# A change to a kernel

A Trainium2 kernel in raw Bass. Each change is traced through the code before it is run; then its result is given, and at the end why.

## The inputs

From the reference program:

~~~python
D_MODEL = 1024
BATCH = 1
SEQ = 1024
DEPTH = 1
GDN_HEADS = 4
GDN_DK = 128
GDN_DV = 128
GDN_CONV = 4
GDN_CHUNK = 64
HG_HEADS = 4
HG_DF = 128
HG_DI = 128
HG_CHUNK = 16
N_BRANCH = 2
NORM_EPS = 1e-6
GDN_QK = GDN_HEADS * GDN_DK
GDN_V = GDN_HEADS * GDN_DV
HG_F = HG_HEADS * HG_DF
HG_I = HG_HEADS * HG_DI
SPLIT_SIZES = [2 * GDN_QK + GDN_V,
               GDN_HEADS,
               GDN_HEADS,
               GDN_V,
               HG_F,
               HG_F,
               HG_I,
               HG_I,
               N_BRANCH * D_MODEL]
IN_COLS = sum(SPLIT_SIZES)
SPLIT_IDX = [int(v) for v in np.cumsum(SPLIT_SIZES)[:-1]]
kernel_name = "hybrid_gdn_hgrn2_gated_merge"
_drawn_inputs = setup_inputs
def setup_inputs(seed: int = 0) -> dict:
    key = jax.random.key(seed)
    ks = jax.random.split(key, 12)
    f32 = jnp.float32
    x = jax.random.normal(ks[0], (BATCH, SEQ, D_MODEL), f32)
    norm_w = 1.0 + 0.02 * jax.random.normal(ks[1], (DEPTH, D_MODEL), f32)
    w_in = jax.random.normal(ks[2], (DEPTH, D_MODEL, IN_COLS), f32) * D_MODEL ** -0.5
    conv_w = jax.random.normal(ks[3], (DEPTH, GDN_CONV, 2 * GDN_QK + GDN_V), f32) * GDN_CONV ** -0.5
    a_log = jnp.log(jax.random.uniform(ks[4], (DEPTH, GDN_HEADS), f32, 1.0, 16.0))
    dt = jnp.exp(jax.random.uniform(ks[5], (DEPTH, GDN_HEADS), f32, np.log(1e-3), np.log(1e-1)))
    dt_bias = dt + jnp.log(-jnp.expm1(-dt))
    gdn_norm_w = 1.0 + 0.02 * jax.random.normal(ks[6], (DEPTH, GDN_DV), f32)
    hg_lb_logits = 0.1 * jax.random.normal(ks[7], (DEPTH, HG_F), f32)
    hg_norm_w = 1.0 + 0.02 * jax.random.normal(ks[8], (DEPTH, HG_DI), f32)
    w_branch = jax.random.normal(ks[9], (DEPTH, N_BRANCH, GDN_V, D_MODEL), f32) * GDN_V ** -0.5
    w_out = jax.random.normal(ks[10], (DEPTH, D_MODEL, D_MODEL), f32) * D_MODEL ** -0.5
    final_norm_w = 1.0 + 0.02 * jax.random.normal(ks[11], (D_MODEL,), f32)
    return {"x": x, "norm_w": norm_w, "w_in": w_in, "conv_w": conv_w, "a_log": a_log,
            "dt_bias": dt_bias, "gdn_norm_w": gdn_norm_w, "hg_lb_logits": hg_lb_logits,
            "hg_norm_w": hg_norm_w, "w_branch": w_branch, "w_out": w_out,
            "final_norm_w": final_norm_w}
def setup_inputs(seed=0):
    import zlib
    import numpy as np
    out = dict(_drawn_inputs(seed))
    spreads = {}
    factors = {'norm_w': 3.095, 'gdn_norm_w': 8.0, 'hg_norm_w': 8.0, 'final_norm_w': 2.827}
    for name, (base, spread) in spreads.items():
        noise = np.random.default_rng([zlib.crc32(name.encode()), seed]).standard_normal(out[name].shape)
        drawn = base * np.exp(spread * noise) if base else spread * noise
        out[name] = __import__('jax').numpy.asarray(drawn.astype(out[name].dtype))
    for name, factor in factors.items():
        out[name] = (out[name] * factor).astype(out[name].dtype)
    return out
~~~

## The kernel

This version passes the check below. Parts that the changes do not touch are left out, as marked.

~~~python
from contextlib import ExitStack
import concourse.bass as bass
from concourse import mybir
F32 = mybir.dt.float32
F32R = mybir.dt.float32r
I32 = mybir.dt.int32
ALU = mybir.AluOpType
ACT = mybir.ActivationFunctionType
P = 128
TOK = 1024
DM = 1024
NT = TOK // P
KS = DM // P
H = 4
HALF = 512
EPS = 1e-6
LV = 7
QSCALE = float(P) ** -0.5
MM = 3 * KS
S_AB, S_QKV, S_HQF, S_HI, S_ZA, S_ZB, S_MERGE = 0, 1, 13, 21, 25, 29, 33
S_OUT = S_MERGE + 3 * KS
# ... lines 22 to 30 left out
ALL_GROUPS = first_group(S_OUT)
def bass_hybrid_gdn_hgrn2(nc, xT, xtok, w_tiles, params, fnorm, consts, out):
    with ExitStack() as ctx:
# ... lines 34 to 36 left out
            def sb(name, shape, dt=F32):
                size = 4
                for n in shape[1:]:
                    size *= n
                t = place(name, shape, dt, top[0])
                top[0] += (size + 31) // 32 * 32
                return t
# ... lines 44 to 47 left out
        sb = stack(top)
        xhi = sb("xhi", [P, KS, TOK], F32R)
        xlo = sb("xlo", [P, KS, TOK], F32R)
# ... lines 51 to 57 left out
        ones = sb("ones", [P, P])
        prm = sb("prm", [P, 64])
        gb_col = sb("gb_col", [P, NT, 2, H])
        col = sb("col", [P, 64])
        ident, tri, pair_mask = cst[:, 0:P], cst[:, P:2 * P], cst[:, 2 * P:3 * P]
        inv_mask = cst[:, 3 * P:3 * P + (LV - 1) * 64].rearrange("p (l n) -> p l n", n=64)
        hg_mask = cst[:, 3 * P + (LV - 1) * 64:].rearrange("p (l n) -> p l n", n=64)
        nw, cw = prm[:, 0:KS], prm[:, 8:56].rearrange("p (c j) -> p c j", j=4)
        gnw, hnw, lbl = prm[:, 56:57], prm[:, 57:58], prm[:, 58:62]
        alog, dtb = prm[0:H, 62:63], prm[0:H, 63:64]
        eps, one = col[:, 0:1], col[:, 1:2]
        nega = col[0:H, 2:3]
        lb, omlb, lbe = col[:, 4:8], col[:, 8:12], col[:, 16:20]
        gcs, gle, kdc = col[:, 12:16], col[:, 16:20], col[:, 20:24]
# ... lines 72 to 74 left out
        X = place("X", [P, 9, 3 * HALF], F32, arena)
        xraw = place("xraw", [P, KS, TOK], F32, arena)
        work = arena + 56 * 1024
        w1 = [work]
# ... lines 79 to 84 stand in the diff
        ab1 = sb("ab1", [H, TOK])
        ab2 = sb("ab2", [H, TOK])
# ... lines 87 to 99 stand in the diff
        vnew = sb("vnew", [P, H, P])
        S = sb("S", [P, H, P])
        U = [sb(f"U{i}", [P, H, P]) for i in range(1, LV)]
        w3 = [work]
        sb = stack(w3)
# ... lines 105 to 111 stand in the diff
        FF = [sb(f"FF{i}", [P, H, P]) for i in range(2)]
        TOT = sb("TOT", [P, H * P])
        HA = sb("HA", [P, H, P])
        kdt = sb("kdt", [P, H, P])
        HS = sb("HS", [P, H, P])
# ... lines 117 to 122 left out
        merged = [place(f"merged{d}", [P, TOK], F32, mat[d]) for d in range(KS)]
# ... lines 124 to 131 left out
        B = [ctx.enter_context(nc.psum_tensor(f"bank{i}", [P, HALF], F32)) for i in range(8)]
# ... lines 133 to 136 left out
        x_sq, x_hi, x_lo, sq_added = sem("x_sq"), sem("x_hi"), sem("x_lo"), sem("sq_added")
# ... lines 138 to 140 left out
        acc_out = [sem("acc_out0"), sem("acc_out1")]
# ... lines 142 to 144 left out
        tap_done, conv_done, silu_done = sem("tap_done"), sem("conv_done"), sem("silu_done")
        ab_row, ab_act, gb_row, gb_turned = sem("ab_row"), sem("ab_act"), sem("gb_row"), sem("gb_turned")
        sq_done, ssq_done, rs_done, qk_norm = sem("sq_done"), sem("ssq_done"), sem("rs_done"), sem("qk_norm")
        gcum_done, gcs_out, dif_done, kv_turned, att_done = (
            sem("gcum_done"), sem("gcs_out"), sem("dif_done"), sem("kv_turned"), sem("att_done"))
        dec_done, egr_done, kdc_done, v_out = sem("dec_done"), sem("egr_done"), sem("kdc_done"), sem("v_out")
# ... lines 151 to 155 left out
        kd_ready = sem("kd_ready")
        ks_done, x0_done, tx_done, vn_done = sem("ks_done"), sem("x0_done"), sem("tx_done"), sem("vn_done")
        o_done, su_done, s_ready, oa_out = sem("o_done"), sem("su_done"), sem("s_ready"), sem("oa_out")
        hi_turned, hi_out = sem("hi_turned"), sem("hi_out")
        o_sq, o_ss, o_rs, o_nrm = sem("o_sq"), sem("o_ss"), sem("o_rs"), sem("o_nrm")
# ... lines 161 to 168 left out
        m_hi, m_lo = sem("m_hi"), sem("m_lo")
        out_done, h_res, h_rs, h_out = sem("out_done"), sem("h_res"), sem("h_rs"), sem("h_out")
# ... lines 171 to 187 left out
        def totals(lv, t, g=None):
# ... lines 189 to 205 left out
        def leave(eng):
            eng.drain().then_inc(phase, 1)
        def enter(eng, n):
            eng.wait_ge(phase, 4 * n)
# ... lines 210 to 244 left out
        def _(pe):
            def gemm(s, n0=0, n1=2 * MM):
                for n in range(n0, n1):
                    half, m = divmod(n, MM)
                    k, term = divmod(m, 3)
                    g = first_group(s) + half
                    if n == 0:
                        pe.wait_ge(w_hi, s + 1)
                        pe.wait_ge(w_lo, s + 1)
                    if m == 0 and s > S_QKV:
                        pe.wait_ge(acc_out[g % 2], g // 2)
                    w = wlo if term == 2 else whi
                    x = xlo if term == 1 else xhi
                    mm = nc.tensor.matmul(B[g % 2][:], w[s % RING][:, k, :], x[:, k, HALF * half:HALF * (half + 1)],
                                          start=(m == 0), stop=(m == MM - 1))
                    if m == MM - 1:
                        mm.then_inc(acc_done, 1)
            def square_sums(src, banks):
# ... lines 263 to 268 stand in the diff
            for k in range(KS):
                pe.wait_ge(x_hi, k + 1)
# ... lines 271 to 281 left out
            for half in range(2):
                pe.wait_ge(sq_added, KS - 1 + half)
                nc.tensor.matmul(B[2 + half][:], ones[:], sqa[:, HALF * half:HALF * (half + 1)],
                                 start=True, stop=True).then_inc(ss_done, 1)
            gemm(S_QKV, 12)
# ... lines 287 to 292 stand in the diff
                    for t in range(NT):
                        mm = nc.tensor.transpose(B[4][:, 64 * t:64 * (t + 1)], gb[:, P * t:P * (t + 1)],
                                                 ident[0:64, 0:64])
                    mm.then_inc(gb_turned, 1)
            leave(pe)
            fed = [0] * NT
            def fill(t, n, upto=2 * MM):
# ... lines 300 to 322 stand in the diff
                for h in range(H):
                    mm = nc.tensor.matmul(B[3][:, P * h:P * (h + 1)], TT[:, h, :], X0[:, P * h:P * (h + 1)],
                                          start=True, stop=True)
                mm.then_inc(tx_done, 1)
            def outputs(t):
                pe.wait_ge(vn_done, t + 1)
                if t < NT - 1:
                    pe.wait_ge(egr_done, t + 2)
# ... lines 331 to 335 left out
                mm.then_inc(o_done, 1)
                for h in range(H):
# ... lines 338 to 348 stand in the diff
                if t:
                    new_values(t - 1)
                pe.wait_ge(qk_norm, t + 1)
                for h in range(H):
                    both = X[:, t + 1, 0:2 * HALF].rearrange("p (g h n) -> p g h n", g=2, h=H)[:, :, h, :]
                    mm = nc.tensor.matmul(B[6 + h // 2][:, 256 * (h % 2):256 * (h % 2 + 1)],
# ... lines 355 to 360 stand in the diff
                mm.then_inc(kv_turned, 1)
                fill(t, 3)
# ... lines 363 to 371 left out
                for lv in range(1, LV):
# ... lines 373 to 413 left out
                    if lv == 4:
                        pe.wait_ge(kg_done, 2 * (t + 1))
                        pe.wait_ge(s_ready, t + 1)
                        if last:
                            pe.wait_ge(kd_ready, t + 1)
                        else:
                            pe.wait_ge(rs_done, 2 * (t + 2))
# ... lines 421 to 424 left out
                fill(t, 2 * MM, upto)
            fill(NT - 1, 2)
            new_values(NT - 1)
            fill(NT - 1, 6)
# ... lines 429 to 441 stand in the diff
                    if turn_hi:
# ... lines 443 to 454 left out
            for t in range(NT):
                fed = [MM * (t % 2) + (12 if t == 0 else 0)]
                def fill(n):
                    n = min(n, MM * (t % 2 + 1) - fed[0])
                    gemm(S_ZA + t // 2, fed[0], fed[0] + n)
                    fed[0] += n
# ... lines 461 to 503 left out
                mm.then_inc(hs_done, 1)
# ... lines 505 to 515 stand in the diff
                gemm(S_MERGE + 3 * d + 1)
                s = S_MERGE + 3 * d + 2
# ... lines 518 to 522 left out
                for half in range(2):
                    part = slice(HALF * half, HALF * (half + 1))
                    for br in range(2):
                        g = first_group(s) + 2 * half + br
                        pe.wait_ge(acc_out[g % 2], g // 2)
# ... lines 528 to 535 left out
            def out_product(t, k, e, last):
                hi, lo = wout(k)
                for term in range(3):
                    m = xlo if term == 1 else xhi
                    w = lo if term == 2 else hi
                    mm = nc.tensor.matmul(B[t][:], m[:, k, P * t:P * (t + 1)], w[:, HALF * e:HALF * (e + 1)],
# ... lines 542 to 558 stand in the diff
            if s < S_OUT + RING:
                return whi[s % RING][:], wlo[s % RING][:]
            k = s - S_OUT
            cut = "p (k n) -> p k n"
            return wohi[:, k, :].rearrange(cut, k=KS), wolo[:, k, :].rearrange(cut, k=KS)
        def split_waits(eng, s):
            eng.wait_ge(s_w[s % 2], 16 * (s // 2 + 1))
            if s >= S_OUT + RING:
                eng.wait_ge(acc_done, ALL_GROUPS)
# ... lines 568 to 570 left out
        def _(act):
            def link(ins, n=[0]):
                n[0] += 1
                ins.then_inc(astep, 1)
                act.wait_ge(astep, n[0])
            def split_hi(s):
                split_waits(act, s)
                nc.scalar.activation(split_target(s)[0], wraw[s % 2][:], ACT.Identity).then_inc(w_hi, 1)
# ... lines 579 to 582 left out
            for k in range(KS):
                act.wait_ge(s_x[k], 16)
                nc.scalar.activation(xhi[:, k, :], xraw[:, k, :], ACT.Identity, scale=nw[:, k:k + 1]).then_inc(x_hi, 1)
                if k >= 2:
                    act.wait_ge(sq_added, k - 1)
                nc.scalar.activation(sqx[k % 2][:], xraw[:, k, :], ACT.Square).then_inc(x_sq, 1)
            split_hi(1)
            for half in range(2):
                act.wait_ge(ss_done, half + 1)
                part = rms[:, HALF * half:HALF * (half + 1)]
                link(nc.scalar.activation(part, B[2 + half][:], ACT.Ln, bias=eps, scale=1.0 / DM))
                nc.scalar.activation(part, part, ACT.Exp, scale=-0.5).then_inc(rms_done, 1)
# ... lines 595 to 605 stand in the diff
                c = s - S_QKV
                dst = X[:, 4 * half + 1:4 * half + 5, P * c:P * (c + 1)]
                nc.scalar.activation(dst, conv[half][:].rearrange("p (t n) -> p t n", n=P),
                                     ACT.Silu).then_inc(silu_done, 1)
            for u in range(2 * (S_HQF - S_QKV)):
                c, half = divmod(u, 2)
                out_of_bank(act, 2 * S_QKV + u)
                if u >= 2:
# ... lines 614 to 650 stand in the diff
                    nc.scalar.activation(vtok[:], B[4][:], ACT.Identity).then_inc(v_out, 1)
                if t:
                    act.wait_ge(o_done, t)
                    nc.scalar.activation(X[:, t - 1, 2 * HALF:3 * HALF], B[5][:], ACT.Identity).then_inc(oa_out, 1)
# ... lines 655 to 659 left out
                for lv in range(1, LV - 1 if t < NT else 1):
# ... lines 661 to 663 left out
                    if lv == 1 and t < NT - 1:
                        norm(t + 1, 0)
                    if lv == 3:
                        split_hi(S_HQF + t + 2)
                    if lv == 4 and t < NT - 1:
# ... lines 669 to 688 stand in the diff
                    hi_copy(u - 1)
            hi_copy(NT - 1)
            leave(act)
            enter(act, 3)
# ... lines 693 to 695 left out
            def forget(t):
# ... lines 697 to 699 left out
                nc.scalar.activation(KR[t % 2][:], tile, ACT.Sigmoid, scale=-1.0).then_inc(hf_sig, 1)
                nc.scalar.activation(FF[t % 2][:], tile, ACT.Sigmoid).then_inc(hf_sig, 1)
            forget(0)
            for t in range(NT):
# ... lines 704 to 712 left out
                nc.scalar.activation(X[:, 0:4, P * t:P * (t + 1)], B[6][:].rearrange("p (h n) -> p h n", n=P),
                                     ACT.Identity).then_inc(ob_out, 1)
# ... lines 715 to 726 stand in the diff
                nc.scalar.activation(yhi[0][:, h, :].rearrange("p (t n) -> p t n", n=P),
                                     X[:, 0:NT, 2 * HALF + P * h:2 * HALF + P * (h + 1)], ACT.Identity).then_inc(y_hi, 1)
            act.wait_ge(y_lo, H)
            for h in range(H):
                nc.scalar.activation(yhi[1][:, h, :], X[:, h, 0:TOK], ACT.Identity).then_inc(y_hi, 1)
            for d in range(KS):
                for r in range(2):
                    for half in range(2):
# ... lines 735 to 751 stand in the diff
                act.wait_ge(h_res, NT + t + 1)
                link(nc.scalar.activation(scr[:], hres[t][:], ACT.Square, accum_out=ssh[:, t, 0:1]))
                link(nc.scalar.activation(rh[:, t:t + 1], ssh[:, t, 0:1], ACT.Ln, bias=eps, scale=1.0 / DM))
                nc.scalar.activation(rh[:, t:t + 1], rh[:, t:t + 1], ACT.Exp, scale=-0.5).then_inc(h_rs, 1)
        @block.gpsimd
        def _(pool):
            def split_lo(s):
                split_waits(pool, s)
                pool.wait_ge(w_hi, s + 1)
                hi, lo = split_target(s)
                nc.gpsimd.tensor_tensor(lo, wraw[s % 2][:], hi.bitcast(F32), ALU.subtract).then_inc(w_lo, 1)
            nc.gpsimd.memset(ones[:], 1.0)
            nc.gpsimd.memset(one, 1.0)
            nc.gpsimd.memset(eps, EPS).then_inc(setup, 1)
            for s in range(S_HQF + 2):
# ... lines 767 to 780 stand in the diff
                for i in (1, 0):
                    part = X[:, t + 1, HALF * i:HALF * (i + 1)]
                    nc.gpsimd.tensor_tensor(part, part, egr[t % 2][:].rearrange("p h n -> p (h n)"),
                                            ALU.mult).then_inc(kg_done, 1)
# ... lines 785 to 813 left out
            for t in range(NT):
                pool.wait_ge(hf_f, t + 1)
                for lv in range(LV):
# ... lines 817 to 819 left out
                    for g in range(2):
                        pool.wait_ge(hl_psum, hlevel(t, lv, g))
                        k_even = blocks(KR[t % 2][:, pair(g), :], s)[:, :, 0, :]
                        nc.gpsimd.tensor_tensor(k_even, k_even,
                                                totals(lv, t, g)[:, :, 1:2].broadcast_to([P, 128 // s, s]),
                                                ALU.mult).then_inc(k_upd, 1)
                    if lv == 2 and t < NT - 1:
                        complement(t + 1)
                if t % 2:
                    split_lo(S_ZA + t // 2 + 2)
                if t:
                    z_apply(t - 1)
# ... lines 832 to 841 stand in the diff
                split_lo(s)
        @block.vector
        def _(dve):
            V = nc.vector
            steps = [0]
            def link(ins):
                steps[0] += 1
                ins.then_inc(dstep, 1)
                dve.wait_ge(dstep, steps[0])
            def take(g, dst, rows_=P):
                dve.wait_ge(acc_done, g + 1)
                half = g % 2
                r = rms[0:rows_, HALF * half:HALF * (half + 1)]
                b = B[half + (4 if g < 2 else 0)][0:rows_, :]
                if len(dst.shape) == 3:
                    r, b = (a.rearrange("p (t n) -> p t n", n=P) for a in (r, b))
                V.tensor_tensor(dst, b, r, ALU.mult).then_inc(acc_out[half], 1)
# ... lines 859 to 879 left out
            def decays(n):
                if n == 0:
                    dve.wait_ge(acc_out[0], 1)
                    dve.wait_ge(acc_out[1], 1)
                    V.tensor_scalar(ab1[:], ab[0:H, :], dtb, 0.0, ALU.add, ALU.max)
                    link(V.tensor_scalar(ab2[:], ab[0:H, :], dtb, None, ALU.add))
                    link(V.tensor_scalar(gb[0:H, :], ab2[:], -1.0, None, ALU.mult))
                    V.tensor_tensor(ab2[:], ab2[:], gb[0:H, :], ALU.min).then_inc(ab_row, 1)
                elif n == 1:
                    dve.wait_ge(ab_act, 1)
                    link(V.tensor_scalar(nega, nega, -1.0, None, ALU.mult))
                    dve.wait_ge(ab_act, 3)
                    link(V.tensor_tensor(ab1[:], ab1[:], ab2[:], ALU.add))
                    V.tensor_scalar(gb[0:H, :], ab1[:], nega, None, ALU.mult).then_inc(gb_row, 1)
                elif n == 2:
                    dve.wait_ge(ab_act, 4)
                    link(V.tensor_scalar(ab[32:32 + H, :], ab[32:32 + H, :], 1.0, None, ALU.add))
                    V.reciprocal(gb[32:32 + H, :], ab[32:32 + H, :]).then_inc(gb_row, 1)
                elif n == 3:
                    link(V.reciprocal(lb, lbe))
                    link(V.tensor_tensor(lbe, lbe, lb, ALU.mult))
                    link(V.tensor_tensor(lb, lbe, lbe, ALU.subtract))
                    V.tensor_scalar(omlb, lb, -1.0, 1.0, ALU.mult, ALU.add)
                elif n == 8:
# ... lines 904 to 927 stand in the diff
                V.scalar_tensor_tensor(out=q, in0=q, scalar=QSCALE, in1=sq[:, 0, :], op0=ALU.mult,
                                       op1=ALU.mult).then_inc(qk_norm, 1)
            def norm_k(t):
                dve.wait_ge(rs_done, 2 * t + 1)
                k = X[:, t + 1, HALF:2 * HALF]
                V.tensor_tensor(k, k, sq[:, 1, :], ALU.mult)
            def differences(t, heads, last):
                dve.wait_ge(gcum_done, t + 1)
                if not last:
                    V.tensor_copy(gcs, B[3][:, 0:H]).then_inc(gcs_out, 1)
                    dve.wait_ge(gcs_out, t + 1)
                for h in heads:
                    V.tensor_scalar(dec[t % 2][:, h, :], B[5][:, P * h:P * (h + 1)], gcs[:, h:h + 1], 0.0,
                                    ALU.subtract, ALU.min)
# ... lines 942 to 947 stand in the diff
                                ALU.mult).then_inc(vn_done, 1)
            def new_state(t):
                dve.wait_ge(su_done, t + 1)
                for h in range(H):
# ... lines 952 to 961 stand in the diff
                dve.wait_ge(att_done, t + 1)
                dve.wait_ge(decm_done, t + 1)
                for h in range(H):
                    ins = V.scalar_tensor_tensor(out=AT[:, h, :],
# ... lines 966 to 970 left out
                V.tensor_tensor(TT[:], TT[:], ident[:, None, :].broadcast_to([P, H, P]), ALU.add).then_inc(tt_first, 1)
                if t:
                    dve.wait_ge(o_done, t)
                for i in range(2):
                    ins = V.tensor_tensor(QK[:, 2 * i:2 * i + 2, :],
                                          B[6 + i][:].rearrange("p (h n) -> p h n", n=2 * P)[:, :, 0:P],
                                          dec[t % 2][:, 2 * i:2 * i + 2, :], ALU.mult)
                ins.then_inc(qk_ready, 1)
# ... lines 979 to 981 left out
                dve.wait_ge(kdc_done, t + 1)
                V.tensor_tensor(kdec[:], B[2][:].rearrange("p (h n) -> p h n", n=P), by_head(kdc),
# ... lines 984 to 989 stand in the diff
                                        B[6 + g][:, 0:128].rearrange("p (h b s) -> p h b s", h=2, s=s),
                                        mask(inv_mask[:, lv - 1, :], s), ALU.mult).then_inc(u_ready, 1)
                    for g in range(2):
# ... lines 993 to 997 left out
                        V.tensor_tensor(part, packed(B[6 + g][:, 128:256], s), part, ALU.add).then_inc(t_ready, 1)
# ... lines 999 to 1008 left out
                    if lv == 5:
                        dve.wait_ge(ks_done, t + 1)
                        dve.wait_ge(v_out, t + 1)
                        V.tensor_tensor(X0[:], vtok[:], B[2][:], ALU.subtract).then_inc(x0_done, 1)
# ... lines 1013 to 1019 left out
            for u in range(NT):
                if u >= 2:
                    dve.wait_ge(hi_turned, u - 1)
# ... lines 1023 to 1029 stand in the diff
            def take_z(u):
                if u >= 2:
                    dve.wait_ge(z_y, u - 1)
                take(2 * S_ZA + u, zr[u % 2][:])
            def forget(t, part):
                f = FF[t % 2]
                if part == 0:
                    dve.wait_ge(hf_sig, 2 * (t + 1))
                    V.tensor_tensor(f[:], f[:], by_head(omlb), ALU.mult).then_inc(hf_f0, 1)
                elif part == 1:
                    dve.wait_ge(hf_f0, t + 1)
                    V.tensor_tensor(f[:], f[:], by_head(lb), ALU.add).then_inc(hf_f, 1)
                else:
# ... lines 1043 to 1045 left out
                    V.tensor_tensor(QP[t % 2][:], X[:, 0:H, P * t:P * (t + 1)], f[:], ALU.mult).then_inc(qf_done, 1)
            def new_hstate(t):
                dve.wait_ge(hs_done, t + 1)
                for h in range(H):
                    ins = V.scalar_tensor_tensor(out=HS[:, h, :], in0=HS[:, h, :], scalar=TOT[:, 504 + h:505 + h],
# ... lines 1051 to 1089 left out
            take_z(NT - 1)
            leave(dve)
# ... lines 1092 to 1101 stand in the diff
                dve.wait_ge(y_hi, H * br + h + 1)
                if br:
                    y, cut = X[:, h, 0:TOK], "p n -> p n"
                    hi, lo = yhi[br][:, h, :], ylo[br][:, h, :]
                else:
# ... lines 1107 to 1112 stand in the diff
            for h in range(H):
# ... lines 1114 to 1120 left out
            for d in range(KS):
                for r in range(2):
                    for half in range(2):
                        if d:
                            dve.wait_ge(m_done, 2 * d)
                        if d or r:
# ... lines 1127 to 1137 stand in the diff
                        g = first_group(S_MERGE + 3 * d + 2) + 2 * half + br
                        dve.wait_ge(acc_done, g + 1)
                        V.tensor_tensor(gate[:, part], B[g % 2][:], gate[:, part], ALU.mult).then_inc(acc_out[g % 2], 1)
# ... lines 1141 to 1154 stand in the diff
                        if t == 0:
                            dve.wait_ge(s_fn, 16)
                        dve.wait_ge(h_rs, t + 1)
                        V.scalar_tensor_tensor(out=hres[t][:], in0=hres[t][:], scalar=rh[:, t:t + 1], in1=fnw[:],
                                               op0=ALU.mult, op1=ALU.mult).then_inc(h_out, 1)
# ... lines 1160 to 1163 left out
    for lv in range(LV):
# ... lines 1165 to 1211 left out
~~~

## The check

Each version is built for the chip and then run in the instruction-level simulator with its race detector on. The run must end, and the outputs must be finite and agree with the reference within bounds. A version can fail by a data race, a semaphore race, a deadlock, NaN or inf, wrong values, a read of memory that it has not written, or a refusal by the build. The simulator fills memory that was never written with NaN and refuses most reads of bytes that still belong to an earlier tile.

## Change 1, to the kernel above

~~~diff
--- before.py
+++ after.py
@@ -79,6 +79,7 @@
         sb = stack(w1)
         pre = sb("pre", [P, 3 + TOK])
         conv = [sb(f"conv{i}", [P, HALF]) for i in range(2)]
+        qkv_end = w1[0]
         sqx = [sb(f"sqx{i}", [P, TOK]) for i in range(2)]
         sqa = sb("sqa", [P, TOK])
         ab = sb("ab", [64, TOK])
@@ -87,13 +88,14 @@
         gb = sb("gb", [64, TOK])
         w2 = [work]
         sb = stack(w2)
-        sq = sb("sq", [P, 2, HALF])
-        dec = [sb(f"dec{i}", [P, H, P]) for i in range(2)]
-        egr = [sb(f"egr{i}", [P, H, P]) for i in range(2)]
         kdec = sb("kdec", [P, H, P])
         vtok = sb("vtok", [P, HALF])
         AT = sb("AT", [P, H, P])
         QK = sb("QK", [P, H, P])
+        w2[0] = max(w2[0], qkv_end)
+        sq = sb("sq", [P, 2, HALF])
+        dec = [sb(f"dec{i}", [P, H, P]) for i in range(2)]
+        egr = [sb(f"egr{i}", [P, H, P]) for i in range(2)]
         T = sb("T", [P, H, P])
         TT = sb("TT", [P, H, P])
         X0 = sb("X0", [P, HALF])
@@ -105,7 +107,7 @@
         hitok = sb("hitok", [P, NT, H, P])
         w3b = [w3[0]]
         hst = [sb(f"hst{i}", [P, HALF]) for i in range(2)]
-        nrm = sb("nrm", [P, HALF])
+        nrm = [sb(f"nrm{i}", [P, HALF]) for i in range(4)]
         sb = stack(w3b)
         QP = [sb(f"QP{i}", [P, H, P]) for i in range(2)]
         KR = [sb(f"KR{i}", [P, H, P]) for i in range(2)]
@@ -263,6 +265,25 @@
                 for i, b in enumerate(banks):
                     mm = nc.tensor.matmul(B[b][:], ones[:], src[:, i, :], start=True, stop=True)
                 return mm
+            def norm_sums(t):
+                pe.wait_ge(sq_done, t + 1)
+                if t:
+                    pe.wait_ge(kd_ready, t)
+                    pe.wait_ge(v_out, t)
+                else:
+                    pe.wait_ge(gb_turned, 2)
+                nc.tensor.matmul(B[4][:], ones[:], sq[:, 1, :], start=True, stop=True).then_inc(ssq_done, 1)
+                nc.tensor.matmul(B[2][:], ones[:], sq[:, 0, :], start=True, stop=True).then_inc(ssq_done, 1)
+            def decay_sums(t):
+                if t:
+                    pe.wait_ge(s_ready, t)
+                if t >= 2:
+                    pe.wait_ge(oa_out, t - 1)
+                nc.tensor.matmul(B[3][:, 0:H], tri, gb_col[:, t, 0, :], start=True, stop=True)
+                for h in range(H):
+                    mm = nc.tensor.matmul(B[5][:, P * h:P * (h + 1)],
+                                          gb_col[:, t, 0, h:h + 1].broadcast_to([P, P]), tri, start=True, stop=True)
+                mm.then_inc(gcum_done, 1)
             pe.wait_ge(setup, 1)
             pe.wait_ge(w_hi, 1)
             pe.wait_ge(w_lo, 1)
@@ -287,6 +308,9 @@
             for s in range(S_QKV + 1, S_HQF):
                 for half in range(2):
                     gemm(s, MM * half, MM * (half + 1))
+                    if s == S_QKV + 2 * H + 2 and half == 0:
+                        norm_sums(0)
+                        decay_sums(0)
                 if s == 4:
                     pe.wait_ge(gb_row, 2)
                     pe.wait_ge(s_cst, 16)
@@ -300,23 +324,6 @@
                 n = min(n, upto - fed[t])
                 gemm(S_HQF + t, fed[t], fed[t] + n)
                 fed[t] += n
-            def norm_sums(t):
-                pe.wait_ge(sq_done, t + 1)
-                if t:
-                    pe.wait_ge(kd_ready, t)
-                    pe.wait_ge(v_out, t)
-                nc.tensor.matmul(B[4][:], ones[:], sq[:, 1, :], start=True, stop=True).then_inc(ssq_done, 1)
-                nc.tensor.matmul(B[2][:], ones[:], sq[:, 0, :], start=True, stop=True).then_inc(ssq_done, 1)
-            def decay_sums(t):
-                if t:
-                    pe.wait_ge(s_ready, t)
-                if t >= 2:
-                    pe.wait_ge(oa_out, t - 1)
-                nc.tensor.matmul(B[3][:, 0:H], tri, gb_col[:, t, 0, :], start=True, stop=True)
-                for h in range(H):
-                    mm = nc.tensor.matmul(B[5][:, P * h:P * (h + 1)],
-                                          gb_col[:, t, 0, h:h + 1].broadcast_to([P, P]), tri, start=True, stop=True)
-                mm.then_inc(gcum_done, 1)
             def new_values(t):
                 pe.wait_ge(x0_done, t + 1)
                 pe.wait_ge(t_ready, level(t, LV - 1, 1))
@@ -338,11 +345,7 @@
                     mm = nc.tensor.matmul(B[3][:, P * h:P * (h + 1)], kdec[:, h, :], vnew[:, h, :],
                                           start=True, stop=True)
                 mm.then_inc(su_done, 1)
-            fill(0, 10)
-            norm_sums(0)
-            pe.wait_ge(gb_turned, 2)
-            decay_sums(0)
-            fill(0, 10)
+            fill(0, 6)
             for t in range(NT):
                 last = t == NT - 1
                 upto = 2 * MM - (14 if last else 0)
@@ -355,6 +358,8 @@
                                           qkv(t)[:, H + h, :], both, start=True, stop=True)
                 mm.then_inc(att_done, 1)
                 pe.wait_ge(dif_done, t + 1)
+                if t == 0:
+                    pe.wait_ge(silu_done, 2 * (S_HQF - S_QKV))
                 for i, b in ((1, 2), (2, 4)):
                     for h in range(H):
                         mm = nc.tensor.transpose(B[b][:, P * h:P * (h + 1)], qkv(t)[:, H * i + h, :], ident)
@@ -429,13 +434,13 @@
             outputs(NT - 1)
             fill(NT - 1, 2 * MM)
             leave(pe)
+            def output_squares(n):
+                pe.wait_ge(o_sq, n + 1)
+                nc.tensor.matmul(B[4 + n % 4][:], ones[:], nrm[n % 4][:], start=True, stop=True).then_inc(o_ss, 1)
             for u in range(NT):
-                gemm(S_HI + u // 2, MM * (u % 2), MM * (u % 2) + 12)
-                pe.wait_ge(o_sq, u + 1)
-                if u:
-                    pe.wait_ge(o_nrm, u)
-                nc.tensor.matmul(B[3][:], ones[:], nrm[:], start=True, stop=True).then_inc(o_ss, 1)
-                gemm(S_HI + u // 2, MM * (u % 2) + 12, MM * (u % 2) + 24)
+                gemm(S_HI + u // 2, MM * (u % 2), MM * (u % 2) + 20)
+                output_squares(u)
+                gemm(S_HI + u // 2, MM * (u % 2) + 20, MM * (u % 2) + 24)
                 if u >= 1:
                     turn_hi = u - 1
                     out_of_bank(pe, 2 * S_HI + turn_hi)
@@ -505,11 +510,12 @@
                 fill(24)
             leave(pe)
             for u in range(NT):
-                gemm(S_ZB + u // 2, MM * (u % 2), MM * (u % 2) + 12)
-                pe.wait_ge(o_sq, NT + u + 1)
-                pe.wait_ge(o_nrm, NT + u)
-                nc.tensor.matmul(B[3][:], ones[:], nrm[:], start=True, stop=True).then_inc(o_ss, 1)
-                gemm(S_ZB + u // 2, MM * (u % 2) + 12, MM * (u % 2) + 24)
+                gemm(S_ZB + u // 2, MM * (u % 2), MM * (u % 2) + 20)
+                if u < 4:
+                    output_squares(NT + 2 * u)
+                gemm(S_ZB + u // 2, MM * (u % 2) + 20, MM * (u % 2) + 24)
+                if u < 4:
+                    output_squares(NT + 2 * u + 1)
             leave(pe)
             for d in range(KS):
                 gemm(S_MERGE + 3 * d)
@@ -542,17 +548,17 @@
                                           start=(k == 0 and term == 0), stop=(k == KS - 1 and term == 2))
                 if last:
                     mm.then_inc(out_done, 1)
-            pe.wait_ge(acc_out[0], ALL_GROUPS // 2)
-            pe.wait_ge(acc_out[1], ALL_GROUPS // 2)
             for k in range(KS):
                 pe.wait_ge(m_hi, k + 1)
                 pe.wait_ge(m_lo, k + 1)
                 pe.wait_ge(w_hi, S_OUT + k + 1)
                 pe.wait_ge(w_lo, S_OUT + k + 1)
-                for t in range(NT):
+                for t in (*range(2, NT), 0, 1):
+                    if k == 0 and t < 2:
+                        pe.wait_ge(acc_out[t], ALL_GROUPS // 2)
                     out_product(t, k, 0, k == KS - 1)
             for t in range(NT):
-                pe.wait_ge(h_res, t + 1)
+                pe.wait_ge(h_res, (t - 2) % NT + 1)
                 for k in range(KS):
                     out_product(t, k, 1, k == KS - 1)
         def split_target(s):
@@ -595,11 +601,21 @@
             nc.scalar.activation(nega, alog, ACT.Exp).then_inc(ab_act, 1)
             act.wait_ge(ab_row, 1)
             nc.scalar.activation(lbe, lbe, ACT.Exp).then_inc(ab_act, 1)
-            act.wait_ge(ab_row, 2)
-            link(nc.scalar.activation(ab2[:], ab2[:], ACT.Exp))
-            nc.scalar.activation(ab2[:], ab2[:], ACT.Ln, bias=one[0:H]).then_inc(ab_act, 1)
-            nc.scalar.activation(ab[32:32 + H, :], ab[32:32 + H, :], ACT.Exp, scale=-1.0).then_inc(ab_act, 1)
             split_hi(2)
+            def squares(t):
+                if t:
+                    act.wait_ge(qk_norm, t)
+                nc.scalar.activation(sq[:].rearrange("p g n -> p (g n)"), X[:, t + 1, 0:2 * HALF],
+                                     ACT.Square).then_inc(sq_done, 1)
+            def norm(t, i):
+                act.wait_ge(ssq_done, 2 * (t + 1) - i)
+                link(nc.scalar.activation(sq[:, i, :], B[2 + 2 * i][:], ACT.Ln, bias=eps))
+                nc.scalar.activation(sq[:, i, :], sq[:, i, :], ACT.Exp, scale=-0.5).then_inc(rs_done, 1)
+            def decays(t):
+                act.wait_ge(dif_done, t + 1)
+                nc.scalar.activation(dec[t % 2][:], dec[t % 2][:], ACT.Exp).then_inc(dec_done, 1)
+                nc.scalar.activation(egr[t % 2][:].rearrange("p h n -> p (h n)"), B[5][:], ACT.Exp).then_inc(egr_done, 1)
+                nc.scalar.activation(kdc, gle, ACT.Exp).then_inc(kdc_done, 1)
             def silu(u):
                 s, half = S_QKV + u // 2, u % 2
                 act.wait_ge(conv_done, u + 1)
@@ -614,37 +630,33 @@
                     act.wait_ge(silu_done, u - 1)
                 nc.scalar.activation(conv[half][:], pre[:, HALF * half:HALF * (half + 1)], ACT.Identity,
                                      scale=cw[:, c, 0:1]).then_inc(tap_done, 1)
+                if u == 1:
+                    act.wait_ge(ab_row, 2)
+                    link(nc.scalar.activation(ab2[:], ab2[:], ACT.Exp))
+                    nc.scalar.activation(ab2[:], ab2[:], ACT.Ln, bias=one[0:H]).then_inc(ab_act, 1)
+                    nc.scalar.activation(ab[32:32 + H, :], ab[32:32 + H, :], ACT.Exp, scale=-1.0).then_inc(ab_act, 1)
                 if u:
                     silu(u - 1)
                 if half:
                     split_hi(S_QKV + c + 2)
+                if u == 2 * H * 2 + 3:
+                    act.wait_ge(silu_done, 2 * H * 2)
+                    act.wait_ge(sq_added, KS)
+                    squares(0)
+                elif u == 2 * H * 2 + 4:
+                    norm(0, 1)
+                    norm(0, 0)
+                elif u == 2 * H * 2 + 6:
+                    decays(0)
             silu(2 * (S_HQF - S_QKV) - 1)
             leave(act)
             enter(act, 1)
             nc.scalar.preload_act_table_set("natural_log_exp_and_others")
-            def squares(t):
-                if t:
-                    act.wait_ge(qk_norm, t)
-                nc.scalar.activation(sq[:].rearrange("p g n -> p (g n)"), X[:, t + 1, 0:2 * HALF],
-                                     ACT.Square).then_inc(sq_done, 1)
-            def norm(t, i):
-                act.wait_ge(ssq_done, 2 * (t + 1) - i)
-                link(nc.scalar.activation(sq[:, i, :], B[2 + 2 * i][:], ACT.Ln, bias=eps))
-                nc.scalar.activation(sq[:, i, :], sq[:, i, :], ACT.Exp, scale=-0.5).then_inc(rs_done, 1)
             def turned_t(t, lv):
                 for g in range(2):
                     act.wait_ge(tt_psum, turned(t, lv, g))
                     nc.scalar.activation(TT[:, pair(g), :].rearrange("p h n -> p (h n)"), B[3 + g][:, 0:256],
                                          ACT.Identity).then_inc(tt_ready, 1)
-            def decays(t):
-                act.wait_ge(dif_done, t + 1)
-                nc.scalar.activation(dec[t % 2][:], dec[t % 2][:], ACT.Exp).then_inc(dec_done, 1)
-                nc.scalar.activation(egr[t % 2][:].rearrange("p h n -> p (h n)"), B[5][:], ACT.Exp).then_inc(egr_done, 1)
-                nc.scalar.activation(kdc, gle, ACT.Exp).then_inc(kdc_done, 1)
-            squares(0)
-            norm(0, 1)
-            norm(0, 0)
-            decays(0)
             for t in range(NT + 1):
                 if t < NT:
                     act.wait_ge(kv_turned, t + 1)
@@ -669,20 +681,28 @@
                         decays(t + 1)
             leave(act)
             enter(act, 2)
-            def out_squares(u, src):
-                if u:
-                    act.wait_ge(o_nrm, u)
-                nc.scalar.activation(nrm[:].rearrange("p (a b) -> p a b", b=P), src, ACT.Square).then_inc(o_sq, 1)
-                act.wait_ge(o_ss, u + 1)
-                link(nc.scalar.activation(nrm[:], B[3][:], ACT.Ln, bias=eps, scale=1.0 / P))
-                nc.scalar.activation(nrm[:], nrm[:], ACT.Exp, scale=-0.5).then_inc(o_rs, 1)
+            def out_squares(n):
+                if n >= 4:
+                    act.wait_ge(o_nrm, n - 3)
+                u = n - NT
+                src = X[:, n, 2 * HALF:3 * HALF] if n < NT else X[:, u // 2, HALF * (u % 2):HALF * (u % 2 + 1)]
+                nc.scalar.activation(nrm[n % 4][:], src, ACT.Square).then_inc(o_sq, 1)
+            def out_rms(n):
+                act.wait_ge(o_ss, n + 1)
+                r = nrm[n % 4][:]
+                link(nc.scalar.activation(r, B[4 + n % 4][:], ACT.Ln, bias=eps, scale=1.0 / P))
+                nc.scalar.activation(r, r, ACT.Exp, scale=-0.5).then_inc(o_rs, 1)
             def hi_copy(u):
                 act.wait_ge(hi_turned, u + 1)
                 c, half = divmod(u, 2)
                 nc.scalar.activation(hitok[:, 4 * half:4 * half + 4, c, :],
                                      B[2][:].rearrange("p (t n) -> p t n", n=P), ACT.Identity).then_inc(hi_out, 1)
+            for n in range(2):
+                out_squares(n)
             for u in range(NT):
-                out_squares(u, X[:, u, 2 * HALF:3 * HALF].rearrange("p (a b) -> p a b", b=P))
+                out_rms(u)
+                if u + 2 < NT:
+                    out_squares(u + 2)
                 if u % 2:
                     split_hi(S_HI + u // 2 + 2)
                 if u:
@@ -715,12 +735,19 @@
             z_gate(NT - 1)
             leave(act)
             enter(act, 4)
+            nc.scalar.preload_act_table_set("natural_log_exp_and_others")
+            for n in range(2):
+                out_squares(NT + n)
+            for n in range(NT):
+                out_rms(NT + n)
+                if n + 2 < NT:
+                    out_squares(NT + n + 2)
+                if n % 4 == 3:
+                    split_hi(S_ZB + n // 4 + 2)
             for u in range(NT):
-                nc.scalar.preload_act_table_set("natural_log_exp_and_others")
-                out_squares(NT + u, X[:, u // 2, HALF * (u % 2):HALF * (u % 2 + 1)].rearrange("p (a b) -> p a b", b=P))
-                if u % 2:
-                    split_hi(S_ZB + u // 2 + 2)
                 z_gate(NT + u)
+                if u in (3, 5):
+                    split_hi(S_ZB + u // 2 + 3)
             leave(act)
             enter(act, 5)
             for h in range(H):
@@ -735,17 +762,16 @@
                         out_of_bank(act, first_group(S_MERGE + 3 * d + r) + half)
                         buf = (gateb if r else merged[d])[:, HALF * half:HALF * (half + 1)]
                         nc.scalar.activation(buf, buf, ACT.Sigmoid).then_inc(g_sig, 1)
-                    if d < KS - 1 or r == 0:
-                        split_hi(S_MERGE + 3 * d + r + 2)
+                    split_hi(S_MERGE + 3 * d + r + 2)
                 if d < KS - 1:
                     split_hi(S_MERGE + 3 * d + 4)
             act.wait_ge(acc_done, first_group(S_OUT - 1))
             for k in range(KS):
                 act.wait_ge(m_done, 2 * (k + 1))
                 nc.scalar.activation(xhi[:, k, :], merged[k][:], ACT.Identity).then_inc(m_hi, 1)
-                if k == KS - 2:
-                    split_hi(S_OUT)
-            for k in range(1, KS):
+                if k == 3:
+                    split_hi(S_OUT + 1)
+            for k in range(2, KS):
                 split_hi(S_OUT + k)
             nc.scalar.preload_act_table_set("natural_log_exp_and_others")
             for t in range(NT):
@@ -767,14 +793,14 @@
                 split_lo(s)
             leave(pool)
             enter(pool, 1)
-            for u in U:
-                nc.gpsimd.memset(u[:], 0.0)
-            nc.gpsimd.memset(S[:], 0.0).then_inc(s_ready, 1)
             def mask_decays(t):
                 pool.wait_ge(dec_done, t + 1)
                 nc.gpsimd.tensor_tensor(dec[t % 2][:], dec[t % 2][:], tri[:, None, :].broadcast_to([P, H, P]),
                                         ALU.mult).then_inc(decm_done, 1)
             mask_decays(0)
+            for u in U:
+                nc.gpsimd.memset(u[:], 0.0)
+            nc.gpsimd.memset(S[:], 0.0).then_inc(s_ready, 1)
             for t in range(NT):
                 pool.wait_ge(egr_done, t + 1)
                 pool.wait_ge(kv_turned, t + 1)
@@ -832,10 +858,12 @@
             z_apply(NT - 1)
             leave(pool)
             enter(pool, 4)
+            split_lo(S_ZB + 2)
+            split_lo(S_ZB + 3)
             for u in range(NT):
-                if u % 2:
-                    split_lo(S_ZB + u // 2 + 2)
                 z_apply(NT + u)
+                if u in (3, 5):
+                    split_lo(S_ZB + u // 2 + 3)
             leave(pool)
             enter(pool, 5)
             for s in range(S_MERGE + 2, NS):
@@ -904,24 +932,6 @@
                     dve.wait_ge(gb_turned, 1)
                     V.tensor_copy(gb_col[:], B[4][:].rearrange("p (t e n) -> p t e n", t=NT, n=32)[:, :, :, 0:H]
                                   ).then_inc(gb_turned, 1)
-            decays(0)
-            for u in range(2 * (S_HQF - S_QKV)):
-                c, half = divmod(u, 2)
-                if u:
-                    dve.wait_ge(conv_done, u)
-                take(2 * S_QKV + u, pre[:, 3 + HALF * half:3 + HALF * (half + 1)])
-                dve.wait_ge(tap_done, u + 1)
-                for j in range(1, 4):
-                    ins = V.scalar_tensor_tensor(out=conv[half][:], in0=pre[:, HALF * half + j:HALF * (half + 1) + j],
-                                                 scalar=cw[:, c, j:j + 1], in1=conv[half][:], op0=ALU.mult,
-                                                 op1=ALU.add)
-                    if j < 3:
-                        link(ins)
-                ins.then_inc(conv_done, 1)
-                if u:
-                    decays(u)
-            leave(dve)
-            enter(dve, 1)
             def norm_q(t):
                 dve.wait_ge(rs_done, 2 * t + 2)
                 q = X[:, t + 1, 0:HALF]
@@ -942,6 +952,29 @@
                 if last:
                     V.tensor_tensor(gle, B[5][:].rearrange("p (h n) -> p h n", n=P)[:, :, P - 1], gcs,
                                     ALU.subtract).then_inc(dif_done, 1)
+            for u in range(2 * (S_HQF - S_QKV)):
+                c, half = divmod(u, 2)
+                if u:
+                    dve.wait_ge(conv_done, u)
+                take(2 * S_QKV + u, pre[:, 3 + HALF * half:3 + HALF * (half + 1)])
+                dve.wait_ge(tap_done, u + 1)
+                for j in range(1, 4):
+                    ins = V.scalar_tensor_tensor(out=conv[half][:], in0=pre[:, HALF * half + j:HALF * (half + 1) + j],
+                                                 scalar=cw[:, c, j:j + 1], in1=conv[half][:], op0=ALU.mult,
+                                                 op1=ALU.add)
+                    if j < 3:
+                        link(ins)
+                ins.then_inc(conv_done, 1)
+                if u:
+                    decays(u - 1)
+                if u == 2 * H * 2 + 5:
+                    norm_k(0)
+                    norm_q(0)
+                    differences(0, (0, 1), False)
+                elif u == 2 * H * 2 + 6:
+                    differences(0, (2, 3), True)
+            leave(dve)
+            enter(dve, 1)
             def new_values(t):
                 dve.wait_ge(tx_done, t + 1)
                 V.tensor_tensor(vnew[:], B[3][:].rearrange("p (h n) -> p h n", n=P), by_head(gb_col[:, t, 1, :]),
@@ -952,10 +985,6 @@
                     ins = V.scalar_tensor_tensor(out=S[:, h, :], in0=S[:, h, :], scalar=egr[t % 2][:, h, P - 1:P],
                                                  in1=B[3][:, P * h:P * (h + 1)], op0=ALU.mult, op1=ALU.add)
                 ins.then_inc(s_ready, 1)
-            norm_k(0)
-            norm_q(0)
-            differences(0, (0, 1), False)
-            differences(0, (2, 3), True)
             for t in range(NT):
                 if t:
                     new_values(t - 1)
@@ -984,6 +1013,8 @@
                                 ALU.mult).then_inc(kd_ready, 1)
                 for lv in range(1, LV):
                     s = 1 << lv
+                    if t == 0 and lv == 1:
+                        dve.wait_ge(s_ready, 1)
                     for g in range(2):
                         dve.wait_ge(u_psum, level(t, lv, g))
                         V.tensor_tensor(even_odd(U[lv - 1][:, pair(g), :], s)[:, :, :, 0, :],
@@ -1023,7 +1054,7 @@
                 take(2 * S_HI + u, hst[u % 2][:])
                 dve.wait_ge(o_rs, u + 1)
                 o = X[:, u, 2 * HALF:3 * HALF]
-                V.scalar_tensor_tensor(out=o, in0=o, scalar=gnw, in1=nrm[:], op0=ALU.mult,
+                V.scalar_tensor_tensor(out=o, in0=o, scalar=gnw, in1=nrm[u % 4][:], op0=ALU.mult,
                                        op1=ALU.mult).then_inc(o_nrm, 1)
             leave(dve)
             enter(dve, 3)
@@ -1092,10 +1123,11 @@
             enter(dve, 4)
             for u in range(NT):
                 take_z(NT + u)
-                dve.wait_ge(o_rs, NT + u + 1)
-                o = X[:, u // 2, HALF * (u % 2):HALF * (u % 2 + 1)]
-                V.scalar_tensor_tensor(out=o, in0=o, scalar=hnw, in1=nrm[:], op0=ALU.mult,
-                                       op1=ALU.mult).then_inc(o_nrm, 1)
+                for n in range(2 * u, min(2 * u + 2, NT)):
+                    dve.wait_ge(o_rs, NT + n + 1)
+                    o = X[:, n // 2, HALF * (n % 2):HALF * (n % 2 + 1)]
+                    V.scalar_tensor_tensor(out=o, in0=o, scalar=hnw, in1=nrm[n % 4][:], op0=ALU.mult,
+                                           op1=ALU.mult).then_inc(o_nrm, 1)
             leave(dve)
             enter(dve, 5)
             def split_y(br, h):
@@ -1107,6 +1139,11 @@
                     y = X[:, 0:NT, 2 * HALF + P * h:2 * HALF + P * (h + 1)]
                     hi, lo = (a[:, h, :].rearrange("p (t n) -> p t n", n=P) for a in (yhi[br], ylo[br]))
                 V.tensor_tensor(lo, y, hi.bitcast(F32), ALU.subtract).then_inc(y_lo, 1)
+            def split_merged(ks):
+                for k in ks:
+                    dve.wait_ge(m_hi, k + 1)
+                    V.tensor_tensor(xlo[:, k, :], merged[k][:], xhi[:, k, :].bitcast(F32),
+                                    ALU.subtract).then_inc(m_lo, 1)
             def take_gate(d, r, half):
                 take(first_group(S_MERGE + 3 * d + r) + half,
                      (gateb if r else merged[d])[:, HALF * half:HALF * (half + 1)])
@@ -1127,11 +1164,9 @@
                             take_gate(d, r, half)
                 if d == KS - 1:
                     dve.wait_ge(acc_done, first_group(S_OUT - 1))
-                    for k in range(KS - 1):
-                        dve.wait_ge(m_hi, k + 1)
-                        V.tensor_tensor(xlo[:, k, :], merged[k][:], xhi[:, k, :].bitcast(F32),
-                                        ALU.subtract).then_inc(m_lo, 1)
                 for half in range(2):
+                    if d == KS - 1:
+                        split_merged(range(3 * half, 3 * half + 3 - half))
                     part = slice(HALF * half, HALF * (half + 1))
                     dve.wait_ge(g_sig, 4 * (d + 1))
                     for br, gate in ((0, merged[d]), (1, gateb)):
@@ -1141,14 +1176,12 @@
                         out_of_bank(dve, g)
                     V.tensor_tensor(merged[d][:, part], merged[d][:, part], gateb[:, part],
                                     ALU.add).then_inc(m_done, 1)
-            dve.wait_ge(m_hi, KS)
-            V.tensor_tensor(xlo[:, KS - 1, :], merged[KS - 1][:], xhi[:, KS - 1, :].bitcast(F32),
-                            ALU.subtract).then_inc(m_lo, 1)
+            split_merged(range(5, KS))
             for e in range(2):
-                for t in range(NT):
+                for i, t in enumerate(range(NT) if e else (*range(2, NT), 0, 1)):
                     if e == 0:
                         dve.wait_ge(s_res[t], 16)
-                    dve.wait_ge(out_done, NT * e + t + 1)
+                    dve.wait_ge(out_done, NT * e + i + 1)
                     part = hres[t][:, HALF * e:HALF * (e + 1)]
                     V.tensor_tensor(part, B[t][:], part, ALU.add).then_inc(h_res, 1)
                     if e:
~~~

### Trace

1. Hunks in order.
- Layout: `qkv_end`; `kdec, vtok, AT, QK` move to the front of w2, `sq, dec, egr` behind `qkv_end`; `nrm` becomes four tiles.
- PE: `norm_sums(0)`/`decay_sums(0)` move into the QKV loop at s=11 half 0 (B2-B5); `fill(0, 6)`; a `silu_done` wait; `output_squares` on B4-B7; output order 2..7,0,1.
- ACT: `ab` work moves to u==1, `squares/norm/decays(0)` to u=19,20,22; `out_squares`/`out_rms` pipelined; splits of S_ZB+2.. and S_OUT.. move.
- Pool: memsets follow `mask_decays(0)`; S_ZB splits move.
- DVE: `decays(u - 1)`; norm and differences of t=0 at u=21,22; an `s_ready` wait; norms in pairs; `split_merged`; out order.

2. Layout. pre takes 4128 bytes rounded, conv 4096, so `qkv_end` = work+8224. The four moved tiles end at 8192, and `max` lifts the stack to 8224. sq is [8224,12320), exactly sqx0; dec [12320,16416) is sqx1; egr [16416,20512) is sqa; T starts at 20512, on ab. Growth is 32 bytes. Could sq land on live sqx? ACT has `act.wait_ge(sq_added, KS)` before `squares(0)`, and all eight additions are done by then. dec is written after gcum_done, which follows sq_done on PE. egr is written by ACT, which earlier waited ss_done 2, the last reads of sqa. kdec, vtok, AT and QK lie on pre/conv but are first written after `enter(..., 1)`. Closed.

3. nrm. After hitok at w3+16384, hst takes 4096, and nrm0-3 are [20480,28672), which is KR and FF. Those are phase 3 tiles; nrm is used in phases 2 and 4, separated by the barriers. zr coexists with KR/FF in phase 3, so nrm should not meet it. Placement of the late residual tiles is left out.

4. Does moving `decays(0)` starve ACT? ACT waits ab_row 1 before lbe's Exp and, now, ab_row 2 at u==1. The printed `decays(0)` gives one increment, onto ab2; the other must come from lines 859 to 879, for lbe. Those precede the loop. DVE u=0 needs tap_done 1 and u=1 needs tap_done 2; ACT issues both taps before waiting for ab_row 2. DVE then runs `decays(0)` at the end of u=1, ACT goes on, and `decays(1)` at u=2 finds ab_act 3. `decays(2)` at u=3 gives gb_row 2 before PE finishes s=4, and `decays(8)` at u=9 gives gb_turned 2. lbe's last use is `decays(3)` at u=4, before gle takes columns 16:20 at u=22. No starvation.

5. The early first chunk. PE finishes gemm(11, half 0), u=20, then waits sq_done 1. ACT u=19 needs take 19, silu(18) and split 12, none needing later PE work. silu_done 16 covers q and k of both halves. PE writes B4 (gb_turned 2 shows the gb copy out), B2 and B3 (read by ACT's rms Ln earlier on that same engine, with links), and B5 (ab's take, acc_out). ACT u=20 does norm. DVE u=21 has rs_done 2 and gcum_done 1. At DVE u=22 the last difference gives dif_done 1, needing tap_done 23, which ACT u=22 issues before `decays(0)`. No cycle. The silu writes of v in X touch columns 1024 up, disjoint from q and k.

6. PE has no `enter` after this. Att into B6/B7 waits qk_norm 1; the transposes into B2/B4 follow it, and DVE's qk_norm came after both rs_done, so ACT's reads of those banks ended. v is covered by `pe.wait_ge(silu_done, 2 * (S_HQF - S_QKV))`, 24. `fill(0, 6)` only issues less early; the closing `fill(t, 2 * MM, upto)` makes it up, and the printed lines show no prefill for t=1.

7. Pool memsets. U's zeros were ordered before DVE's U writes through decm_done. Now mask precedes them; is there a hole? `if t == 0 and lv == 1: dve.wait_ge(s_ready, 1)` precedes the first U write, and PE reads U after u_ready. Each Q7 core runs its share in turn (the Trainium skill, GPSIMD Engine Reference), so the S memset's completion implies U's. S is read after PE's s_ready waits. Covered.

8. Phase 2 pipeline. out_squares(n), n>=4, waits o_nrm n-3, the use of nrm[n%4] by n-4. Bank 4+n%4 was read by out_rms(n-4) earlier on ACT, linked, before o_sq n+1. At u=1 ACT's split follows out_rms(1); PE finishes its last four matmuls without ACT. PE's turn into B2 is independent of B4-B7. Last: out_rms(7), no further squares. Phase 3's first writes to B4-B7 are partly unseen, but its operands come from engines past `enter(..., 3)`.

9. Phase 4 by hand. DVE u=0: take_z(8), norms 8, 9; u=1: take_z(9), norms 10, 11, o_nrm 12. DVE u=2: take_z(10) waits z_y 9, hence z_gate(8), which ACT issues only after out_rms(15). Can ACT get there? out_squares(15) needs o_nrm 12: supplied by DVE u=1. o_ss 16 needs PE gemms u=0..3; u=3 needs only take_z(9). Yes. Weights 29 and 30 were split in phase 3. Split 31 at n=3 follows gemm 29; split 32 at n=7 follows gemm 30. Split 33 after z_gate(11) needs gemms u=2,3, i.e. takes 8 and 9, both done. Split 34 after z_gate(13) needs u=4,5, i.e. takes 10 and 11. Pool's splits 31, 32 come first and need only w_hi. All of 31..34 appear once.

10. Tail. Splits: d=7 r=1 gives S_OUT (57), then 58 at k=3, then 59..64, in order. Danger: DVE half 1 runs `split_merged(range(3, 5))` and waits m_hi 5, while ACT before k=4 is in split 58, which needs gemm 55's slot free. Gemm 56 has groups half 0/1 by br 0/1; those of half 1 need acc_out of half 0, given by DVE before half 1. So gemm 56 completes; gemm 55 completed before ACT passed `act.wait_ge(acc_done, first_group(S_OUT - 1))`, so ACT issues k=4, DVE goes on. Half 0 splits 0,1,2 need m_hi 3, issued before split 58. xlo is rewritten after acc_done first_group(S_OUT-1); gemm 56 comes through y. k 5..7 follow m_done 16. No cycle.

11. Output order. PE e=0 completes 2..7,0,1; DVE takes the same list with i+1. For e=1 PE waits `(t - 2) % NT + 1`: t=0 7, t=1 8, t=2 1, t=7 6, each the position of that bank. B0/B1 wait `ALL_GROUPS // 2` before k=0. e=1 uses natural order on both sides, and ACT's h_res NT+t+1 matches.

12. Each moved access has a wait. The riskiest is DVE half 1 against ACT's split 58, closed by ACT's earlier wait for `acc_done` first_group(S_OUT-1); next is out_squares(15), closed by paired norms giving o_nrm 12. What remains is unseen placement and split waits. The forecast is a pass.

Verdict before the run: it passes the check (chance of passing: 84 in 100).

### Result

The version passed the check.

## Why change 1 passed

A near version failed with a data race:

~~~text
RaceCondition: Single-core race (core 0)
WRITE(X_65) without proper synchronization with prior op READ(X_65) which is PE instruction #659, but this WRITE is only synchronized with PE instructions through #641.
Prior Instruction I-1114 :  PE Matmult out=[dt.float32@bank4_set+384:[[512, 128], [1, 128]]] in=[dt.float32@cst_60_set:[[1216, 128], [1, 128]], dt.float32@X_65_set+2944:[[13824, 128], [1, 128]]] start_tensor_calc=True stop_tensor_calc=True is_transpose=True tile_size=(128, 128) tile_position=(0, 0)  update:S[kv_turned]++1
[cut]
~~~

From that version to this one:

~~~diff
--- before.py
+++ after.py
@@ -359,4 +359,6 @@
                 mm.then_inc(att_done, 1)
                 pe.wait_ge(dif_done, t + 1)
+                if t == 0:
+                    pe.wait_ge(silu_done, 2 * (S_HQF - S_QKV))
                 for i, b in ((1, 2), (2, 4)):
                     for h in range(H):
~~~

The place most easily broken is PE's first read of v. In the old kernel `norm_q(0)` and `differences(0, ...)` ran after `enter(dve, 1)`, so `qk_norm` and `dif_done` followed ACT's `leave(act)` and all 24 SiLU writes. The change moves them into DVE's u = 21 and 22. `dif_done` 1 can then come before `silu(22)`, which ACT issues only in its u = 23 turn. PE has no `enter` here, so its waits on `qk_norm` and `dif_done` no longer cover v.

The added `pe.wait_ge(silu_done, 2 * (S_HQF - S_QKV))` waits for 24, which is every SiLU write.

The near version differs only by the two lines of that wait. Its message names PE's transpose into bank4+384 as the prior read, at X offset 2944. With rows of 1536, that is row 1, column 1408: v, head 3, token block 0. The write is not named. It is likely `silu(22)`, whose `dst` has `P * c` = 1408 and rows 1 to 4. It was ordered with PE only through #641, while the read is #659.

The deciding rule comes from the code and the message: a write and a read on different engines need a semaphore between them. The architecture page likewise says that engines synchronize only through semaphores. Without the wait a chip could transpose stale v (not run).

The trace in hindsight. The forecast was right. Step 6 decided it: it quotes the `silu_done` wait and says "v is covered by" it, "24", though it does not show how early `dif_done` can come. Step 12 ranked other accesses as riskiest. Steps 3, 4, 9 and 10 rested partly on left-out lines: the placement of `zr` and the residual tiles, the other `ab_row` increment, and the ring depth behind the split waits. In the simulator the pass settles those doubts for this run.

To carry over. When first-iteration work is moved ahead of a phase barrier, list the reads on other engines that relied on its semaphores to imply the barrier, and check that each has a wait on the actual producer's last write.
